# A change to a kernel

A Trainium2 kernel in raw Bass. Each change is traced through the code before it is run; then its result is given, and at the end why.

## The inputs

From the reference program:

~~~python
D_MODEL = 1024
BATCH = 1
SEQ = 512
DEPTH = 2
HEAD_DIM = 64
N_EVEN = (DEPTH + 1) // 2
N_ODD = DEPTH // 2
NORM_EPS = 1e-6
D_FF = ((8 * D_MODEL // 3 + 255) // 256) * 256
POOL_WINDOWS = (2, 4, 8, 16)
POOL_GROUPS = len(POOL_WINDOWS)
POOL_WIDTH = D_MODEL // 4
POOL_GC = POOL_WIDTH // POOL_GROUPS
ATTN_Q_HEADS = (3 * D_MODEL // 4) // HEAD_DIM
ATTN_KV_HEADS = ATTN_Q_HEADS // 3
GQA_GROUP = ATTN_Q_HEADS // ATTN_KV_HEADS
WINDOW = 128
ATTN_BLOCK = 128
ROPE_THETA = 10000.0
EVEN_IN = POOL_WIDTH + (ATTN_Q_HEADS + 2 * ATTN_KV_HEADS) * HEAD_DIM
EVEN_MIX = POOL_WIDTH + ATTN_Q_HEADS * HEAD_DIM
CONV_CH = D_MODEL // 2
CONV_K = 31
SSM_INNER = D_MODEL
SSM_HEAD_DIM = 64
SSM_HEADS = SSM_INNER // SSM_HEAD_DIM
SSM_GROUPS = 4
SSM_STATE = 128
SSM_CONV = 4
SSM_CHUNK = 128
SSM_XBC = SSM_INNER + 2 * SSM_GROUPS * SSM_STATE
ODD_IN = 2 * CONV_CH + SSM_INNER + SSM_XBC + 2 * SSM_HEADS
ODD_MIX = CONV_CH + SSM_INNER
GRID_W = 64
Q_BLOCK = 128
EPS = 1e-6
def setup_inputs(seed=0):
    out = dict(first_inputs(seed))
    for name, value in second_inputs(seed + 1).items():
        if name != "x":
            out[name + "_2"] = value
    return out
def setup_inputs(seed=0):
    import zlib
    import numpy as np
    out = dict(_drawn_inputs(seed))
    spreads = {}
    factors = {'ev_sink': 8.0,
     'cv_ln_b': 4.383,
     'ssm_conv_b': 2.782,
     'q_norm_g_2': 7.412,
     'k_norm_g_2': 7.501,
     'q_a_norm_g_2': 5.779}
    for name, (base, spread) in spreads.items():
        noise = np.random.default_rng([zlib.crc32(name.encode()), seed]).standard_normal(out[name].shape)
        drawn = base * np.exp(spread * noise) if base else spread * noise
        out[name] = jnp.asarray(drawn.astype(out[name].dtype))
    for name, factor in factors.items():
        out[name] = (out[name] * factor).astype(out[name].dtype)
    return out
~~~

## The kernel

This version passes the check below. Parts that the changes do not touch are left out, as marked.

~~~python
from contextlib import ExitStack
import concourse.bass as bass
import numpy as np
from concourse import mybir
P = 128
S = 512
D = 1024
KD = D // P
F = 2816
NF = F // P
EPS = 1e-6
RING = 6
AHEAD = 5
HALF = S // 2
# ... lines 15 to 17 left out
PIECES = 4
# ... lines 19 to 24 left out
STAT, SPREAD = 5, 6
# ... lines 26 to 29 left out
HD = 64
# ... lines 31 to 43 left out
QR, KR = 3, 2
# ... lines 45 to 50 left out
class Counts:
    def __init__(self):
        self.blocks = 0
        self.tiles = 0
# ... lines 55 to 57 left out
        self.norms = 0
        self.xr = 0
        self.xn = 0
# ... lines 61 to 66 left out
    def copy(self):
        k = Counts()
        k.blocks, k.tiles, k.hidden, k.sums, k.squares = self.blocks, self.tiles, self.hidden, self.sums, self.squares
        k.norms, k.xr, k.xn, k.units, k.heads = self.norms, self.xr, self.xn, self.units, self.heads
# ... lines 71 to 75 left out
class Chain:
    def __init__(self, eng, sem):
        self.eng, self.sem, self.n = eng, sem, 0
    def step(self, ins):
        self.n += 1
        ins.then_inc(self.sem, 1)
        return self.n
    def link(self, ins):
        self.eng.wait_ge(self.sem, self.step(ins))
def build(nc, t, stop=99):
    with ExitStack() as ctx:
        def sb(name, shape, dt=F32):
            return ctx.enter_context(nc.sbuf_tensor(name, shape, dt))
        def sem(name):
            return ctx.enter_context(nc.semaphore(name))
# ... lines 91 to 98 left out
        w_raw, = over("w_lo", ("w_raw", [P, RING, 1024], F32))
        w_lo = sb("w_lo", [P, RING, 1024], F32R)
        w_hi = sb("w_hi", [P, RING, 1024], F32R)
        ident = sb("ident", [P, P])
        meancol = sb("meancol", [P, 6])
        gains = sb("gains", [P, 20, KD])
# ... lines 105 to 107 left out
        tmp = sb("tmp", [P, 2, S])
# ... lines 109 to 134 left out
        o_sum, o_product = sqsum[:], tmp[:]
# ... lines 136 to 149 left out
        with ExitStack() as same:
            scores = [same.enter_context(nc.psum_tensor(f"scores{i}", [P, 2, S], F32)) for i in range(2)]
        bank = [ctx.enter_context(nc.psum_tensor(f"bank{i}", [P, S], F32)) for i in range(8)]
        gains_loaded, x_loaded = sem("gains_loaded"), [sem(f"x_loaded{i}") for i in range(PIECES)]
        pool_made, dve_made = sem("pool_made"), sem("dve_made")
        w_loaded = [sem(f"w_loaded{i}") for i in range(RING)]
        w_rounded, w_rest = sem("w_rounded"), sem("w_rest")
        blocks_done, acc_drained = sem("blocks_done"), sem("acc_drained")
        silu_done, hh_done, hl_done = sem("silu_done"), sem("hh_done"), sem("hl_done")
        y_squared, sum_used = sem("y_squared"), sem("sum_used")
        dve_step = sem("dve_step")
        x_ready, x_squared = sem("x_ready"), sem("x_squared")
        squares_added, c_added = sem("squares_added"), sem("c_added")
        squares_summed, std_ready = sem("squares_summed"), sem("std_ready")
        h_ready = sem("h_ready")
        rstd_ready, spread_ready = sem("rstd_ready"), sem("spread_ready")
# ... lines 166 to 171 stand in the diff
        scores_ready, rowmax_ready, probs_ready = sem("scores_ready"), sem("rowmax_ready"), sem("probs_ready")
        sums_inverted, probs_scaled = sem("sums_inverted"), sem("probs_scaled")
        turned_a, turned_b, copied_a, copied_b = sem("turned_a"), sem("turned_b"), sem("copied_a"), sem("copied_b")
        attended, head_rounded, head_split = sem("attended"), sem("head_rounded"), sem("head_split")
        a_ready, glu_done, xbc_done, z_done = sem("a_ready"), sem("glu_done"), sem("xbc_done"), sem("z_done")
        xbc_convolved, conv_tap, conv_added, conv_product = (
            sem(n) for n in ("xbc_convolved", "conv_tap", "conv_added", "conv_product"))
        dt_arg, dt_exp, dt_log, steps_ready = sem("dt_arg"), sem("dt_exp"), sem("dt_log"), sem("steps_ready")
        parts_ready = sem("parts_ready")
        centered, normed, g_silu, g_rounded, g_split = (sem(n) for n in ("centered", "normed", "g_silu", "g_rounded", "g_split"))
        cb_summed, cb_copied = sem("cb_summed"), sem("cb_copied")
        xbc_drained, xbc_begun, g_made = sem("xbc_drained"), sem("xbc_begun"), sem("g_made")
        conv_made, conv_copied = sem("conv_made"), sem("conv_copied")
        decays_spread, exps_ready, weighted = sem("decays_spread"), sem("exps_ready"), sem("weighted")
        scanned, pair_read, gated = sem("scanned"), sem("pair_read"), sem("gated")
        up_done, rstd2_ready, cn_ready = sem("up_done"), sem("rstd2_ready"), sem("cn_ready")
        gate_ready, merged, merged_rounded, merged_split = (sem(n) for n in ("gate_ready", "merged", "merged_rounded", "merged_split"))
# ... lines 189 to 193 left out
        def drained(n):
            return ACCS + n + 1
        widths = []
        rounded = [0]
        def half(h):
            return slice(h * HALF, (h + 1) * HALF)
        def load(sp, g, src):
            if g >= RING:
                sp.wait_ge(blocks_done, block_done(g - RING))
            sp.dma_start(w_raw[:, g % RING, 0:src.shape[1]], src).then_inc(w_loaded[g % RING], 16)
        def round_to(act, n):
            for g in range(rounded[0], min(n, len(widths))):
                act.wait_ge(w_loaded[g % RING], (g // RING + 1) * 16)
                act.activation(w_hi[:, g % RING, 0:widths[g]], w_raw[:, g % RING, 0:widths[g]], ACT.Copy)\
                   .then_inc(w_rounded, 1)
                rounded[0] = g + 1
        def round_ahead(act, g):
            round_to(act, g + AHEAD + 1)
        def rest_block(pool, g):
            slot, width = g % RING, widths[g]
            pool.wait_ge(w_rounded, g + 1)
            for at in range(0, width, PIECE):
                part = slice(at, min(at + PIECE, width))
                ins = pool.tensor_tensor(w_lo[:, slot, part], w_raw[:, slot, part], w_hi[:, slot, part].bitcast(F32), ALU.subtract)
            ins.then_inc(w_rest, 1)
        def three(pe, out, slot, k, hi, lo, first, last):
            wh, wl = w_hi[:, slot, k * P:(k + 1) * P], w_lo[:, slot, k * P:(k + 1) * P]
            pe.matmul(out, wh, hi, start=first, stop=False)
            pe.matmul(out, wh, lo, start=False, stop=False)
            return pe.matmul(out, wl, hi, start=False, stop=last)
        def products(pe, out, slot, hi, lo, first, last):
            for k in range(len(hi)):
                mm = three(pe, out, slot, k, hi[k], lo[k], first and k == 0, last and k == len(hi) - 1)
            mm.then_inc(blocks_done, 1)
        def sum_squares(pe, src, first, mean=0, to=STAT):
            for n in range(4):
                mm = pe.matmul(bank[to][:, n:n + 1], src[:, n * P:(n + 1) * P], meancol[:, mean:mean + 1],
                               start=first and n == 0, stop=True, skip_group_check=True)
            mm.then_inc(squares_summed, 1)
        def spread(pe, c, to=SPREAD):
            pe.wait_ge(rstd_ready, c.norms + 1)
            for n in range(4):
                mm = pe.transpose(bank[to][:, n * P:(n + 1) * P], stat[:, 1, n:n + 1].to_broadcast([P, P]), ident[:])
            mm.then_inc(spread_ready, 1)
# ... lines 238 to 240 left out
        def rstd(dve, c):
            dve.wait_ge(std_ready, c.at("std") + 1)
            dve.reciprocal(stat[:, 1, 0:4], stat[:, 0, 0:4]).then_inc(rstd_ready, 1)
            dve.wait_ge(spread_ready, c.norms + 1)
# ... lines 245 to 254 left out
        def post_spread_pe(pe, e, h):
            pe.wait_ge(rstd_ready, e.norms + 1 + h)
            for n in (2 * h, 2 * h + 1):
                mm = pe.transpose(bank[SPREAD + h][:, (n - 2 * h) * P:(n - 2 * h + 1) * P],
                                  stat[:, 1, n:n + 1].to_broadcast([P, P]), ident[:])
            mm.then_inc(spread_ready, 1)
# ... lines 261 to 264 left out
        def post_rstd_dve(dve, e, h):
            dve.wait_ge(std_ready, e.at("std") + 1 + h)
            dve.reciprocal(stat[:, 1, 2 * h:2 * h + 2], stat[:, 0, 2 * h:2 * h + 2]).then_inc(rstd_ready, 1)
        def post_end(c):
            c.norms += 2
            c.add("std", 2)
            c.squares += 2
        def tail_pe(pe, k, e, parts):
            T, g = k.tiles, k.blocks
            for h in range(2):
                pe.wait_ge(acc_drained, acc_free(T + h))
                n = 0
                for b, (hi, lo) in enumerate(parts):
                    if h == 0:
                        pe.wait_ge(w_rest, g + b + 1)
                    for q in range(len(hi)):
# ... lines 281 to 284 left out
                        mm = three(pe, bank[(T + h) % ACCS][:, 0:HALF], (g + b) % RING, q, hi[q][:, half(h)], lo[q][:, half(h)],
# ... lines 286 to 293 left out
        def tail_square_act(act, c, e, h, y=None):
            if y is not None:
                act.wait_ge(acc_drained, drained(e.tiles - 2 + h))
                src = y[:, KD - 1, half(h)]
            else:
                act.wait_ge(*((half_done, e.at("half")) if h == 0 else (blocks_done, block_done(e.blocks - 1))))
                src = bank[(e.tiles - 2 + h) % ACCS][:, 0:HALF]
            act.activation(sq[:, 1, half(h)], src, ACT.Square).then_inc(y_squared, 1)
        def tail_copy_dve(dve, e, h, y, added):
            src = bank[(e.tiles - 2 + h) % ACCS][:, 0:HALF]
            if added:
                dve.wait_ge(*((half_done, e.at("half")) if h == 0 else (blocks_done, block_done(e.blocks - 1))))
                dve.tensor_tensor(y[:, KD - 1, half(h)], y[:, KD - 1, half(h)], src, ALU.add).then_inc(acc_drained, 1)
            else:
                dve.wait_ge(y_squared, e.at("ysq") - 1 + h)
                dve.tensor_copy(y[:, KD - 1, half(h)], src).then_inc(acc_drained, 1)
        def grow_dve(dve, ch, e, gain, y, added, short, low):
            tail_copy_dve(dve, e, 0, y, added)
            post_rstd_dve(dve, e, 0)
            at = {}
            def scaled(i):
                h, k = divmod(i, KD)
                if i % KD == 0:
                    dve.wait_ge(spread_ready, e.norms + 1 + h)
                if i >= 4:
                    dve.wait_ge(x_ready, e.xr + i - 3)
                at[i] = ch.step(dve.scalar_tensor_tensor(
                    out=tmp[:, i // 2 % 2, half(i % 2)], in0=y[:, k, half(h)], scalar=gains[:, gain, k:k + 1],
                    in1=bank[SPREAD + h][:, 0:HALF], op0=ALU.mult, op1=ALU.mult))
            scaled(0)
            for i in range(2 * KD):
                h, k = divmod(i, KD)
                dve.wait_ge(dve_step, at[i])
                dve.tensor_tensor(x[:, k, half(h)], x[:, k, half(h)], tmp[:, i // 2 % 2, half(i % 2)], ALU.add)\
                   .then_inc(x_ready, 1)
                if i == (3 if added or short else 5):
                    tail_copy_dve(dve, e, 1, y, added)
                if i == (5 if short else 6):
                    post_rstd_dve(dve, e, 1)
                    dve.wait_ge(acc_drained, drained(e.tiles - 1))
                if i + 1 < 2 * KD:
# ... lines 335 to 340 stand in the diff
            c = e.copy()
            if prev is not None:
                post_end(c)
            def low(i):
                h, k = divmod(i, KD)
                dve.wait_ge(xh_ready, c.xn + i + 1)
                dve.scalar_tensor_tensor(out=xl[:, k, half(h)], in0=x[:, k, half(h)], scalar=gains[:, gain, k:k + 1],
                                         in1=xh[:, k, half(h)].bitcast(F32), op0=ALU.mult, op1=ALU.subtract)\
                   .then_inc(xl_ready, 1)
            if prev is None:
                for i in range(2 * KD):
                    low(i)
            else:
                grow_dve(dve, ch, e, *prev, low)
            dve.wait_ge(x_squared, c.at("sq") + 2 * KD)
            for k in range(1, KD):
                ins = dve.tensor_tensor(sqsum[:], work[:, 0, :] if k == 1 else sqsum[:], work[:, k, :], ALU.add)
                if k < KD - 1:
                    ch.link(ins)
                else:
                    ins.then_inc(x_added, 1)
            rstd(dve, c)
            ch.link(dve.tensor_copy(factor, bank[SPREAD][:]))
        def pre_act(act, e, gain, first, y=None, short=False):
            c, L = e.copy(), e.blocks
            if not first:
# ... lines 367 to 371 left out
            for i in range(2 * KD):
                h, k = divmod(i, KD)
                if first:
                    act.wait_ge(x_loaded[i // (2 * KD // PIECES)], 16)
                else:
                    act.wait_ge(x_ready, e.xr + i + 1)
                act.activation(xh[:, k, half(h)], x[:, k, half(h)], ACT.Copy, scale=gains[:, gain, k:k + 1])\
                   .then_inc(xh_ready, 1)
                act.activation(work[:, k, half(h)], x[:, k, half(h)], ACT.Square).then_inc(x_squared, 1)
                if i == (1 if short else 3) and not first:
# ... lines 382 to 388 stand in the diff
                if i == 2 * KD - 3:
                    round_to(act, L + FIRST)
            round_to(act, L + RING)
            std(act, c, 1)
        def pre_pe(pe, e, first, opened):
            B, T = e.blocks, e.tiles
            c = e.copy()
            if not first:
# ... lines 397 to 403 stand in the diff
                    out, slot = bank[(T + j) % ACCS][:, half(h)], (B + j) % RING
                    pe.matmul(out, w_hi[:, slot, k * P:(k + 1) * P], xh[:, k, half(h)], start=k == 0, stop=False)
                    pe.matmul(out, w_lo[:, slot, k * P:(k + 1) * P], xh[:, k, half(h)], start=False, stop=False)
            def low(i, tiles):
                h, k = divmod(i, KD)
                pe.wait_ge(xl_ready, c.xn + i + 1)
                for j in tiles:
                    out, slot = bank[(T + j) % ACCS][:, half(h)], (B + j) % RING
# ... lines 412 to 418 stand in the diff
                    post_spread_pe(pe, e, 1)
                pe.wait_ge(xh_ready, c.xn + i + 1)
                high(i, range(opened))
                for j in lows(i):
                    low(j, range(opened))
            for j in range(opened, FIRST):
                pe.wait_ge(acc_drained, acc_free(T + j))
                pe.wait_ge(w_rest, B + j + 1)
                for k in range(KD):
# ... lines 428 to 436 left out
        def pre_end(c, first):
            if not first:
                post_end(c)
                c.xr += 2 * KD
            c.norms += 1
# ... lines 442 to 445 left out
            c.xn += 2 * KD
        def square(act, c, k, src):
            if k >= 2:
                act.wait_ge(squares_added, c.at("added") + max(1, k - 2))
            act.activation(sq[:, k % 2, :], src[:, k, :], ACT.Square).then_inc(x_squared, 1)
        def add_squares(pool, c, n=KD):
            for k in range(1, n):
                pool.wait_ge(x_squared, c.at("sq") + k + 1)
                if k >= 2:
                    pool.wait_ge(squares_added, c.at("added") + k - 1)
                pool.tensor_tensor(sqsum[:], sq[:, 0, :] if k == 1 else sqsum[:], sq[:, k % 2, :], ALU.add)\
                    .then_inc(squares_added, 1)
        def norm_dve(dve, c, src, gain):
            rstd(dve, c)
            def scaled(k):
                if k >= 2:
                    dve.wait_ge(xl_ready, c.xn + k - 1)
                dve.scalar_tensor_tensor(
                    out=tmp[:, k % 2, :], in0=src[:, k, :], scalar=gain(k),
                    in1=bank[SPREAD][:], op0=ALU.mult, op1=ALU.mult).then_inc(xn_ready, 1)
            scaled(0)
            for k in range(KD):
                if k + 1 < KD:
                    scaled(k + 1)
                dve.wait_ge(xh_ready, c.xn + k + 1)
                dve.tensor_tensor(xl[:, k, :], tmp[:, k % 2, :], xh[:, k, :].bitcast(F32), ALU.subtract)\
                   .then_inc(xl_ready, 1)
            dve.wait_ge(xl_ready, c.xn + KD)
        def norm_end(c):
            c.norms += 1
            c.add("std", 1)
            c.add("sq", KD)
            c.add("added", KD - 1)
            c.squares += 1
            c.xn += KD
            c.add("xnr", KD)
        def y_act(act, c, m, y):
            act.wait_ge(sum_used, c.sums + m + 1)
            act.wait_ge(acc_drained, drained(c.tiles + m))
# ... lines 485 to 487 left out
        def tail_act(act, c, last, nblk):
            round_to(act, last + 1 + min(RING - nblk, FIRST - 1))
# ... lines 490 to 497 left out
        def out_end(c):
# ... lines 499 to 501 left out
            c.add("half", 1)
# ... lines 503 to 510 left out
        def ffn_pe(pe, c, e):
            B, T = c.blocks, c.tiles
            for j in range(FIRST, 2 * NF):
                pe.wait_ge(acc_drained, acc_free(T + j))
                pe.wait_ge(w_rest, B + j + 1)
# ... lines 516 to 527 left out
        def ffn_act(act, c, e):
            B, T, H = c.blocks, c.tiles, c.hidden
            for n in range(NF):
                for j in (2 * n, 2 * n + 1):
                    round_ahead(act, B + j)
                act.wait_ge(acc_drained, drained(T + 2 * n))
# ... lines 534 to 539 left out
        def ffn_dve(dve, ch, c):
            B, T, H = c.blocks, c.tiles, c.hidden
            for n in range(NF):
# ... lines 543 to 550 left out
                dve.wait_ge(acc_drained, drained(T + 2 * n + 1))
                dve.tensor_tensor(h[:, n % 2, :], h[:, n % 2, :], sig[:, n % 2, :], ALU.mult).then_inc(h_ready, 1)
                dve.wait_ge(hh_done, H + n + 1)
                dve.tensor_tensor(hl[:, n, :], h[:, n % 2, :], hh[:, n, :].bitcast(F32), ALU.subtract).then_inc(hl_done, 1)
# ... lines 555 to 563 left out
        def stream_sp(sp, g, arr, n, at=None, then=None):
# ... lines 565 to 568 left out
        def stream_pool(pool, g, n):
            for j in range(n):
                rest_block(pool, g + j)
        def xs_of(hi, lo, n, first=0):
            return [hi[:, first + k, :] for k in range(n)], [lo[:, first + k, :] for k in range(n)]
        def take_block(pe, c):
            g = c.blocks
            pe.wait_ge(w_rest, g + 1)
# ... lines 577 to 584 left out
        def out_pe(pe, c, e, parts, first=0):
            for m in range(first, KD - 1):
# ... lines 587 to 589 left out
        def out_act(act, c, nblk, g0, y, done=0):
            load_sqrt(act)
            for m in range(KD - 1):
                for b in range(nblk):
                    if nblk * m + b >= done:
                        round_to(act, min(g0 + nblk * m + b + AHEAD + 1, g0 + nblk * (KD - 1) + RING))
# ... lines 596 to 648 left out
        def attend_dve(dve, ch, c, units, turned):
            n = len(units)
            for s in range(n + BEHIND + 3):
                if s < n:
# ... lines 653 to 658 left out
                    if u["nsink"] is not None:
                        ch.link(dve.scalar_tensor_tensor(out=r[:, 2:4], in0=r[:, 0:2], scalar=-u["scale"], in1=u["nsink"],
                                                         op0=ALU.mult, op1=ALU.min))
                        dve.tensor_tensor(r[:, 6:8], r[:, 2:4], u["nsink"], ALU.subtract).then_inc(rowmax_ready, 1)
# ... lines 663 to 681 left out
                if 0 <= e < n and e % 4 == 3:
                    u, hd = units[e], c.heads + e // 4
                    dve.wait_ge(head_rounded, hd + 1)
                    dve.tensor_tensor(u["lo"], bank[HEADS[hd % 2]][:], u["hi"].bitcast(F32), ALU.subtract)\
                       .then_inc(head_split, 1)
        def attend_act(act, c, units, turned):
            n = len(units)
            for s in range(n + BEHIND + 2):
# ... lines 690 to 696 left out
                if s < n:
# ... lines 698 to 704 left out
                    for side in range(2):
                        scale = u["scale"] if u["col"] is None else stat[:, 0, u["col"] + side:u["col"] + side + 1]
                        ins = act.activation(pbuf[:, g % 4, side, 0:u["keys"]], scores[g % 2][:, side, 0:u["keys"]], ACT.Exp,
                                             bias=r[:, 2 + side:3 + side], scale=scale,
                                             accum_out=r[:, 4 + side:5 + side])
                    ins.then_inc(probs_ready, 1)
# ... lines 711 to 726 left out
        def even_units():
            units = []
            for j, pair in enumerate(EVEN_PAIRS):
                keys = pair[0] // 3 // 2
                for n in range(NB):
                    lo, hi = max(n - 1, 0), min(n + 1, NB - 1)
                    halves = (slice(0, HD), slice(HD, P))
                    units.append(dict(
                        q=[[e_qk[half, 2 + j, n * P:(n + 1) * P]] for half in halves],
                        k=[[e_qk[half, keys, lo * P:(hi + 1) * P]] for half in halves],
                        keys=(hi - lo + 1) * P, scale=HD ** -0.5, col=None, n=n, nsink=e_nsink[:, j, :],
                        masks=[((m - lo) * P, mask) for m, mask in ((n - 1, 0), (n + 1, 1)) if lo <= m <= hi],
                        v=[[e_v[:, keys, m * P + half.start:m * P + half.stop] for m in range(lo, hi + 1)] for half in halves],
                        hi=m_hi[:, 2 + j, :], lo=m_lo[:, 2 + j, :]))
            return units
        even_turned = [tmp, e_u[:, :, 0:S]]
# ... lines 743 to 760 left out
        def even_pe(pe, c, e):
            k = Counts()
            k.blocks = c.blocks + FIRST
            for n, (kind, i) in list(enumerate(EVEN_ORDER))[FIRST:]:
# ... lines 765 to 768 left out
                elif kind == "turn":
                    pe.wait_ge(acc_drained, acc_free(tile))
                    pe.wait_ge(acc_drained, drained(c.tiles + EVEN_ORDER.index(("val", i))))
# ... lines 772 to 784 left out
            pe.wait_ge(acc_drained, drained(c.tiles + len(EVEN_ORDER) - 1))
# ... lines 786 to 795 left out
            def pooled_part():
                pe.wait_ge(pool_split, 2)
                pe.wait_ge(w_rest, B + OPEN)
# ... lines 799 to 806 left out
        def even_act(act, c):
            g = c.blocks
            for n, (kind, i) in enumerate(EVEN_ORDER):
# ... lines 810 to 816 left out
                if kind == "grp":
                    act.wait_ge(acc_drained, drained(c.tiles + n))
                    act.activation(m_hi[:, i, :], tmp[:, i, :], ACT.Copy).then_inc(pool_rounded, 1)
# ... lines 820 to 823 left out
        def even_dve(dve, ch, c):
# ... lines 825 to 830 left out
            def tables():
                for q in range(2):
                    ch.link(dve.tensor_tensor(e_tab[:, q * S:(q + 1) * S], e_tab[:, q * S:(q + 1) * S], bank[SPREAD][:], ALU.mult))
            side = c.at("side")
            def pools(i):
                dve.wait_ge(acc_drained, drained(c.tiles + 1))
# ... lines 837 to 846 left out
                dve.tensor_tensor(e_pw[:, i, :], e_pw[:, i, :], u[:, 8:8 + S], ALU.subtract).then_inc(pooled, 1)
            for n, (kind, i) in enumerate(EVEN_ORDER):
# ... lines 849 to 861 left out
                elif kind == "rot":
# ... lines 863 to 866 left out
                    dve.tensor_tensor(tmp[:, i % 2, :], src, e_tab[:, S:2 * S], ALU.mult).then_inc(acc_drained, 1)
                    dve.wait_ge(acc_drained, drained(c.tiles + n))
                    dve.tensor_tensor(e_qk[:, i - 2, :], e_qk[:, i - 2, :], tmp[:, i % 2, :], ALU.add)\
                       .then_inc(rotated, 1)
                elif kind == "grp":
# ... lines 872 to 874 left out
                    dve.tensor_scalar(tmp[:, i, :], src, e_small[:, i:i + 1], None, ALU.mult).then_inc(acc_drained, 1)
                    dve.wait_ge(pool_rounded, i + 1)
                    dve.tensor_tensor(m_lo[:, i, :], tmp[:, i, :], m_hi[:, i, :].bitcast(F32), ALU.subtract)\
# ... lines 878 to 888 left out
            dve.wait_ge(acc_drained, drained(c.tiles + len(EVEN_ORDER) - 1))
# ... lines 890 to 898 left out
        TURNS = {s: [(q, half)] for half, first in ((0, 0), (1, 12)) for q, s in enumerate(range(first, first + 4))}
# ... lines 900 to 905 left out
        DWC = 5
# ... lines 907 to 916 left out
        def odd_pool(pool, c):
# ... lines 918 to 933 left out
            pool.wait_ge(acc_drained, drained(c.tiles + len(ORDER_ODD) - 1))
# ... lines 935 to 969 left out
        def odd_pe(pe, c, e):
# ... lines 971 to 990 left out
            pe.wait_ge(acc_drained, drained(T - 1))
# ... lines 992 to 999 left out
            for s in range(n + SCAN + 1):
# ... lines 1001 to 1023 left out
                elif s == VAR_AT:
                    pe.wait_ge(squares_added, c.at("added") + CONV_T - 1)
# ... lines 1026 to 1060 left out
            pe.wait_ge(w_rest, B + 4)
            for k4 in range(CONV_T):
                pe.wait_ge(g_split, k4 + 1)
                if k4 == 2:
                    pe.wait_ge(squares_added, k.at("added") + KD - 1)
# ... lines 1066 to 1069 left out
            for k8 in range(KD):
                pe.wait_ge(xl_ready, c.xn + k8 + 1)
# ... lines 1072 to 1080 left out
        def odd_act(act, c):
# ... lines 1082 to 1089 left out
            for at, (kind, n) in enumerate(ORDER_ODD):
# ... lines 1091 to 1104 left out
                if n < 2 * CONV_T and n % 2 == 1:
                    i = n // 2
                    act.wait_ge(acc_drained, drained(T + n))
# ... lines 1108 to 1113 left out
                elif n > 2 * CONV_T + 16:
                    i = n - 2 * CONV_T - 17
                    act.wait_ge(acc_drained, drained(T + at))
# ... lines 1117 to 1155 left out
            for i in range(CONV_T):
# ... lines 1157 to 1165 left out
                act.activation(g_hi[:, i, :], tmp[:, i % 2, :], ACT.Copy).then_inc(g_rounded, 1)
            std(act, y_k, 1)
            for j in range(KD):
                act.wait_ge(xn_ready, c.at("xnr") + j + 1)
                act.activation(xh[:, j, :], tmp[:, j % 2, :], ACT.Copy).then_inc(xh_ready, 1)
            k.tiles = T + len(ORDER_ODD)
            out_act(act, k, 2, B + LAST, o_y, 1)
        def odd_dve(dve, ch, c):
# ... lines 1174 to 1184 left out
            def tap():
# ... lines 1186 to 1190 left out
                ins = conv(dve, i, j, bank[DWC + i][:])
                if j == TAPS[-1]:
                    ins.then_inc(conv_made, 1)
# ... lines 1194 to 1197 left out
            for at, (kind, n) in enumerate(ORDER_ODD):
                src = bank[(T + at) % ACCS]
                if kind == "ta":
                    dve.wait_ge(side_done, side + 1)
                    dve.tensor_copy(o_at, src[:, 0:P]).then_inc(acc_drained, 1)
                    dve.wait_ge(acc_drained, drained(T + at))
                    dve.scalar_tensor_tensor(out=o_bt, in0=o_at, scalar=-1.0, in1=o_at, op0=ALU.mult, op1=ALU.min).then_inc(dt_arg, 1)
                    continue
                if kind == "tb":
# ... lines 1207 to 1209 left out
                    dve.wait_ge(acc_drained, drained(T + at))
# ... lines 1211 to 1219 left out
                    dve.tensor_tensor(o_r3[64:96, :], Bq, o_part[:], ALU.subtract).then_inc(parts_ready, 1)
                    continue
                if kind == "tc":
                    dve.wait_ge(side_done, side + 3)
                    dve.wait_ge(dt_log, 1)
                    dve.tensor_tensor(o_nr[:].rearrange("p a b -> p (a b)"), o_ln, src[:, 0:P], ALU.subtract).then_inc(acc_drained, 1)
                    continue
                dve.wait_ge(blocks_done, block_done(B + n))
                if n < 2 * CONV_T:
# ... lines 1229 to 1231 left out
                    if n % 2:
                        dve.wait_ge(glu_done, i + 1)
                        ins = dve.tensor_tensor(o_g[:, i, :], o_g[:, i, :], work[:, i % 2, :], ALU.mult)
                        if i < CONV_T - 1:
                            ch.link(ins)
                        else:
                            ins.then_inc(g_made, 1)
# ... lines 1239 to 1241 left out
                if n < 2 * CONV_T + 16:
                    i = n - 2 * CONV_T
                    if i >= 2:
                        dve.wait_ge(xbc_done, i - 1)
                        dve.sem_inc(acc_drained, 1)
# ... lines 1247 to 1254 left out
                    for j, (a, b, d) in ((0, (2, S, -2)), (1, (1, S, -1)), (3, (0, S - 1, 1))):
# ... lines 1256 to 1258 left out
                        ins = dve.scalar_tensor_tensor(out=o[:, a:b], in0=src[:, a + d:b + d], scalar=w(j), in1=o[:, a:b],
# ... lines 1260 to 1262 left out
                        else:
                            ins.then_inc(xbc_convolved, 1)
                elif n == 2 * CONV_T + 16:
                    dve.wait_ge(xbc_done, 16)
                    dve.sem_inc(acc_drained, 2)
                    dve.tensor_tensor(A, src[0:32, :], factor[0:32, :], ALU.mult).then_inc(acc_drained, 1)
                    dve.wait_ge(acc_drained, drained(T + at))
# ... lines 1270 to 1296 left out
            for s in range(n + SCAN + 1):
# ... lines 1298 to 1300 left out
                elif s in (MEAN_AT + 4, MEAN_AT + 5):
                    dve.wait_ge(spread_ready, c.norms + 1)
                    for i in (0, 1) if s == MEAN_AT + 4 else (2, 3):
                        dve.tensor_tensor(o_cv[:, i, :], o_cv[:, i, :], bank[1][:], ALU.subtract).then_inc(centered, 1)
# ... lines 1305 to 1307 left out
                elif s in (VAR_AT + 4, VAR_AT + 5):
                    dve.wait_ge(spread_ready, c.norms + 2)
# ... lines 1310 to 1319 left out
                for q, half in TURNS.get(s, ()):
                    dve.wait_ge(cb_summed, staged + 1)
                    dve.tensor_copy(o_xt[:, q, half * S:(half + 1) * S], bank[staged % 2][:]).then_inc(cb_copied, 1)
# ... lines 1323 to 1337 left out
            for i in range(CONV_T):
                dve.wait_ge(g_rounded, i + 1)
                dve.tensor_tensor(g_lo[:, i, :], tmp[:, i % 2, :], g_hi[:, i, :].bitcast(F32), ALU.subtract)\
# ... lines 1341 to 1343 left out
            k.norms += 2
# ... lines 1345 to 1351 left out
        CQ, KV, GK, GQ = 0, 1, 2, 3
# ... lines 1353 to 1366 left out
        def grouped_units():
            halves = (slice(0, HD), slice(HD, P))
            return [dict(q=[[b_qk[half, j, n * P:(n + 1) * P]] for half in halves], k=[[b_qk[half, 4, :]] for half in halves],
                         keys=S, col=8 * j + 2 * n, n=n, nsink=None, masks=[],
                         v=[[b_va[:, m * P + half.start:m * P + half.stop] for m in range(4)] for half in halves],
# ... lines 1372 to 1383 left out
        mix2_turned = [tmp, b_turned]
# ... lines 1385 to 1399 left out
        def mix2_end(c):
# ... lines 1401 to 1408 left out
            c.xn += QR + KR
# ... lines 1410 to 1426 left out
        def mix2_pe(pe, c, e):
# ... lines 1428 to 1448 left out
            for kind, i in ORDER2:
# ... lines 1450 to 1459 left out
                elif kind == "turn":
                    pe.wait_ge(acc_drained, acc_free(tile))
                    pe.wait_ge(acc_drained, drained(c.tiles + TILES2.index(("va", 0))))
# ... lines 1463 to 1477 left out
                elif kind in ("rot", "rotkr", "rotup"):
# ... lines 1479 to 1482 left out
                    pe.wait_ge(acc_drained, drained(c.tiles + TILES2.index(made)))
                    pe.wait_ge(tables_loaded, 48 + 32 * (c.at("tables") + 1))
                    pe.matmul(out, turn, src, start=True, stop=True).then_inc(side_done, 1)
                elif kind in ("upr", "upn"):
                    u = UPS2.index((kind, i))
                    pe.wait_ge(acc_drained, acc_free(tile))
                    if u == 0:
                        pe.wait_ge(xl_ready, c.xn + QR + KR)
                    if u % 2 == 0:
                        up_slot = take_block(pe, k)
                    for q in range(QR):
                        at = (u % 2 * QR + q) * P
                        wh, wl = w_hi[:, up_slot, at:at + P], w_lo[:, up_slot, at:at + P]
# ... lines 1496 to 1499 left out
                elif kind == "kn":
# ... lines 1501 to 1503 left out
                    for q in range(KR):
                        at = (i * KR + q) * P
                        wh, wl = w_hi[:, kn_slot, at:at + P], w_lo[:, kn_slot, at:at + P]
# ... lines 1507 to 1510 left out
                else:
# ... lines 1512 to 1515 left out
                    for q in range(KR):
                        wh, wl = (w[:, vb_slot, q * S:(q + 1) * S] for w in (w_hi, w_lo))
# ... lines 1518 to 1521 left out
            pe.wait_ge(acc_drained, drained(c.tiles + len(TILES2) - 1))
# ... lines 1523 to 1529 left out
            for m in range(KD):
# ... lines 1531 to 1536 left out
                for q, (hi, lo) in enumerate(((ya_hi, ya_lo), (yb_hi, yb_lo))):
                    pe.wait_ge(acc_drained, acc_free(k.tiles))
                    out = bank[k.tiles % ACCS][:]
                    for j in range(4):
                        at = (4 * q + j) * P
                        wh, wl = w_hi[:, slot, at:at + P], w_lo[:, slot, at:at + P]
# ... lines 1543 to 1550 left out
        def mix2_act(act, c, layer):
# ... lines 1552 to 1554 left out
            for kind, i in ORDER2:
# ... lines 1556 to 1564 left out
                if kind in ("qk", "cq", "kv"):
                    q = NORMS2.index((kind, i))
                    act.wait_ge(acc_drained, drained(T + n))
# ... lines 1568 to 1571 left out
                elif kind == "spread" and i >= RAWS:
                    for q in range(QR if i == RAWS else KR):
                        j = q if i == RAWS else QR + q
                        if q == (QR if i == RAWS else KR) - 1:
                            act.wait_ge(acc_drained, drained(T + n))
                        else:
                            act.wait_ge(cn_ready, (QR + KR - 2) * c.at("tables") + (q if i == RAWS else QR - 1 + q) + 1)
                        act.activation(c_hi[:, j, :], tmp[:, j % 2, :], ACT.Copy).then_inc(xh_ready, 1)
# ... lines 1580 to 1583 left out
            for m in range(KD):
                for q in range(2):
                    round_ahead(act, g)
                    g += 1
                    act.wait_ge(acc_drained, drained(T + 4 * m + q))
# ... lines 1589 to 1596 left out
        def mix2_dve(dve, ch, c):
# ... lines 1598 to 1600 left out
            xn = c.xn
            n, lins = -1, 0
            for kind, i in ORDER2:
                if kind == "add":
                    first, many = (0, QR) if i == CQ else (QR, KR)
                    dve.wait_ge(x_squared, c.at("sq") + first + many)
                    for q in range(first + 1, first + many):
                        ins = dve.tensor_tensor(b_sq(first), b_sq(first), b_sq(q), ALU.add)
                        if q < first + many - 1:
                            ch.link(ins)
                    ins.then_inc(c_added, 1)
# ... lines 1612 to 1646 left out
                elif kind == "spread":
# ... lines 1648 to 1650 left out
                    for q in range(many):
                        j = q if i == RAWS else QR + q
                        if j >= 2:
                            dve.wait_ge(xl_ready, xn + j - 1)
                        dve.scalar_tensor_tensor(out=tmp[:, j % 2, :], in0=c_raw[:, j, :], scalar=b_small[:, 2 + j:3 + j],
                                                 in1=src[:], op0=ALU.mult, op1=ALU.mult)\
                           .then_inc(acc_drained if q == many - 1 else cn_ready, 1)
                        dve.wait_ge(xh_ready, xn + j + 1)
                        dve.tensor_tensor(c_lo[:, j, :], tmp[:, j % 2, :], c_hi[:, j, :].bitcast(F32), ALU.subtract)\
                           .then_inc(xl_ready, 1)
                    dve.wait_ge(xl_ready, xn + j + 1)
# ... lines 1662 to 1698 left out
            for m in range(KD):
# ... lines 1700 to 1708 left out
                dve.wait_ge(acc_drained, drained(T + 4 * m + 3))
                dve.tensor_tensor(work[:, 2, :], work[:, 2, :], work[:, 3, :], ALU.add).then_inc(merged, 1)
                dve.wait_ge(merged_rounded, G + m + 1)
                dve.tensor_tensor(mm_lo[:, m, :], work[:, 2, :], mm_hi[:, m, :].bitcast(F32), ALU.subtract)\
# ... lines 1713 to 1742 left out
        def ffn2_act(act, c, e):
            B, T, H = c.blocks, c.tiles, c.hidden
            for part in range(2):
                for j in range(NH):
                    round_ahead(act, B + j)
                    act.wait_ge(acc_drained, drained(T + j))
# ... lines 1749 to 1762 left out
        def ffn2_dve(dve, ch, c):
            B, T, H = c.blocks, c.tiles, c.hidden
            for part in range(2):
                for j in range(NH):
# ... lines 1767 to 1772 left out
                    dve.tensor_tensor(hl2[:, j, :], h[:, j % 2, :], hh2[:, j, :].bitcast(F32), ALU.subtract)\
# ... lines 1774 to 1805 left out
        def _(sp):
            c = Counts()
            sp.dma_start(gains[:], t["gains"]).then_inc(gains_loaded, 16)
            for n, (kind, i) in enumerate(PHASES):
                pre_end(c, n == 0)
                if kind == "ffn":
                    ffn_sp(sp, c, i)
                elif kind == "even":
                    even_sp(sp, c)
                elif kind == "odd":
                    odd_sp(sp, c)
                elif kind == "mix2":
                    mix2_sp(sp, c, i)
                else:
                    ffn2_sp(sp, c, i)
# ... lines 1821 to 1827 stand in the diff
        def _(pool):
            c = Counts()
            pool.memset(ident[:], 0.0).then_inc(pool_made, 1)
            pool.wait_ge(pool_made, 1)
            pool.affine_select(out=ident[:], in_=ident[:], compare_op=ALU.not_equal, fill=1.0, base=0,
                               pattern=[[-1, P]], channel_multiplier=1).then_inc(pool_made, 1)
            for n, (kind, i) in enumerate(PHASES):
                pre_end(c, n == 0)
                e = ended(kind, c)
                if kind == "odd":
                    odd_pool(pool, c)
                elif kind in ("even", "mix2"):
                    before = 12 + AHEAD if kind == "even" else len(LINS2) + 4 + AHEAD
# ... lines 1841 to 1849 stand in the diff
            pe.wait_ge(pool_made, 2)
            pe.wait_ge(dve_made, 6)
            for n, (kind, i) in enumerate(PHASES):
                pre_pe(pe, c, n == 0, OPEN)
                pre_end(c, n == 0)
                e = ended(kind, c)
                if kind == "ffn":
                    ffn_pe(pe, c, e)
                elif kind == "even":
                    even_pe(pe, c, e)
# ... lines 1860 to 1863 left out
                else:
                    ffn2_pe(pe, c, e)
                c = e
            post_sums_pe(pe, c, 1)
            post_spread_pe(pe, c, 1)
        @block.scalar
        def _(act):
            c = Counts()
            for i in range(PIECES):
# ... lines 1873 to 1879 stand in the diff
                pre_end(c, n == 0)
                e = ended(kind, c)
                if kind == "ffn":
                    ffn_act(act, c, e)
                elif kind == "even":
                    even_act(act, c)
                elif kind == "odd":
                    odd_act(act, c)
                elif kind == "mix2":
# ... lines 1889 to 1891 left out
                prev = y_b if kind == "ffn2" else None
                c = e
            tail_square_act(act, c, c, 0, prev)
            post_std_act(act, c, 0)
            tail_square_act(act, c, c, 1, prev)
            post_std_act(act, c, 1)
        @block.vector
        def _(dve):
            c = Counts()
            ch = Chain(dve, dve_step)
            dve.sem_inc(acc_drained, ACCS)
            dve.sem_inc(hl_done, 2)
            dve.sem_inc(sum_used, 2)
            for n, width in enumerate((D, CONV_T * P, QR * P, KR * P)):
                dve.memset(meancol[:, n:n + 1], 1.0 / width).then_inc(dve_made, 1)
            ch.link(dve.memset(meancol[:, 4:6], 0.0))
            dve.memset(meancol[0:HD, 4:5], 1.0 / HD).then_inc(dve_made, 1)
            dve.memset(meancol[HD:P, 5:6], 1.0 / HD).then_inc(dve_made, 1)
# ... lines 1910 to 1915 stand in the diff
                pre_end(c, n == 0)
                if kind == "ffn":
                    ffn_dve(dve, ch, c)
                elif kind == "even":
                    even_dve(dve, ch, c)
                elif kind == "odd":
                    odd_dve(dve, ch, c)
                elif kind == "mix2":
                    mix2_dve(dve, ch, c)
                else:
# ... lines 1926 to 1932 stand in the diff
def columns(v):
    return v.reshape(-1, P).T
def even_table():
    f = np.float32
    inv = (f(1.0) / (f(10000.0) ** (np.arange(0, HD, 2, dtype=f) / f(HD)))).astype(f)
    ang = (inv[np.arange(P) % 32][:, None] * np.arange(S, dtype=f)[None]).astype(f)
    q, j = np.arange(P)[:, None], np.arange(P)[None]
    mask = np.concatenate([np.where(j >= q, 0, NEG), np.zeros((P, P)), np.where(j <= q, 0, NEG)], 1)
    s = np.arange(S)
# ... lines 1942 to 1944 left out
def rotation(n, width, first=0):
    r = np.zeros((n, n), np.float32)
    for p in range(first, n):
        low = (p - first) % width < width // 2
        r[p + (width // 2 if low else -width // 2), p] = -1 if low else 1
    return r
def second_table():
    f = np.float32
    row, col = np.repeat(np.arange(S // 64), 64).astype(f), np.tile(np.arange(64), S // 64).astype(f)
    def angles(dim):
        half = dim // 2
        inv = (f(10000.0) ** (-np.arange(0, half, 2, dtype=f) / f(half))).astype(f)
# ... lines 1957 to 1961 left out
def lay_out(a):
# ... lines 1963 to 1970 left out
    r["gains"] = np.ascontiguousarray(np.concatenate(g).reshape(20, KD, P).transpose(2, 0, 1))
# ... lines 1972 to 1979 left out
    for g in range(4):
        half = slice(g % 2 * HD, g % 2 * HD + HD)
        wg[half, g // 2, half] = a["ev_pool_w"][0, g]
# ... lines 1983 to 2006 left out
    ins, ups, kvs, gates, outs, smalls, fup, fdown = ([] for _ in range(8))
    for i in range(2):
        w = a["w_in_2"][i]
        kr = np.tile(w[:, 1408:1440], (1, 4))
        ins.append(tiles_of(np.concatenate([w[:, 768:1408], w[:, 512:640], w[:, a_cols], kr, w[:, 640:768]], 1)))
# ... lines 2012 to 2027 left out
    for name, parts in (("b_in", ins), ("b_up", ups), ("b_kv", kvs), ("b_gates", gates), ("b_out", outs),
# ... lines 2029 to 2042 left out
~~~

## The check

Each version is built for the chip and then run in the instruction-level simulator with its race detector on. The run must end, and the outputs must be finite and agree with the reference within bounds. A version can fail by a data race, a semaphore race, a deadlock, NaN or inf, wrong values, a read of memory that it has not written, or a refusal by the build. The simulator fills memory that was never written with NaN and refuses most reads of bytes that still belong to an earlier tile.

## Change 1, to the kernel above

~~~diff
--- before.py
+++ after.py
@@ -166,6 +166,7 @@
         xn_ready, xh_ready, xl_ready = sem("xn_ready"), sem("xh_ready"), sem("xl_ready")
         half_done, x_added = sem("half_done"), sem("x_added")
         stored = sem("stored")
+        second_rest, x_scaled, x_pooled = sem("second_rest"), sem("x_scaled"), sem("x_pooled")
         side_done, raw_copied, rotated = sem("side_done"), sem("raw_copied"), sem("rotated")
         tables_loaded, odd_loaded = sem("tables_loaded"), sem("odd_loaded")
         pooled, pool_rounded, pool_split = sem("pooled"), sem("pool_rounded"), sem("pool_split")
@@ -335,6 +336,38 @@
                     scaled(i + 1)
                 for j in lows(i):
                     low(j)
+        def last_dve(dve, e, gain, y, added):
+            tail_copy_dve(dve, e, 0, y, added)
+            post_rstd_dve(dve, e, 0)
+            def scaled(i):
+                h, k = divmod(i, KD)
+                if i % KD == 0:
+                    dve.wait_ge(spread_ready, e.norms + 1 + h)
+                if i >= 4:
+                    dve.wait_ge(*((x_ready, e.xr + i // 2 - 1) if i % 2 else (x_pooled, i // 2 - 1)))
+                dve.scalar_tensor_tensor(out=tmp[:, i // 2 % 2, half(i % 2)], in0=y[:, k, half(h)], scalar=gains[:, gain, k:k + 1],
+                                         in1=bank[SPREAD + h][:, 0:HALF], op0=ALU.mult, op1=ALU.mult).then_inc(x_scaled, 1)
+            scaled(0)
+            for i in range(2 * KD):
+                h, k = divmod(i, KD)
+                if i + 1 < 2 * KD and i != KD - 1:
+                    scaled(i + 1)
+                if i % 2:
+                    dve.wait_ge(x_scaled, i + 1)
+                    dve.tensor_tensor(x[:, k, half(h)], x[:, k, half(h)], tmp[:, i // 2 % 2, half(i % 2)], ALU.add)\
+                       .then_inc(x_ready, 1)
+                if i == 3:
+                    tail_copy_dve(dve, e, 1, y, added)
+                if i == 6:
+                    post_rstd_dve(dve, e, 1)
+                    dve.wait_ge(acc_drained, drained(e.tiles - 1))
+                if i == KD - 1:
+                    scaled(i + 1)
+        def last_pool(pool, e):
+            for i in range(0, 2 * KD, 2):
+                h, k = divmod(i, KD)
+                pool.wait_ge(x_scaled, i + 1)
+                pool.tensor_tensor(x[:, k, half(h)], x[:, k, half(h)], tmp[:, i // 2 % 2, half(i % 2)], ALU.add).then_inc(x_pooled, 1)
         def lows(i):
             return [j for j in (i - 1, i) if j >= 0 and (j < i) == (j % KD < KD - 1)]
         def pre_dve(dve, ch, e, gain, prev):
@@ -382,7 +415,7 @@
                     tail_square_act(act, c, e, 1, y)
                 if i == (3 if short else 5) and not first:
                     post_std_act(act, e, 1)
-                if i == 1:
+                if i == (3 if first else 1):
                     round_to(act, L + OPEN)
                 if i == KD:
                     round_to(act, L + (FIRST if first else FIRST - 1))
@@ -397,7 +430,8 @@
                 post_end(c)
             for j in range(opened):
                 pe.wait_ge(acc_drained, acc_free(T + j))
-            pe.wait_ge(w_rest, B + opened)
+            if not first:
+                pe.wait_ge(w_rest, B + opened)
             def high(i, tiles):
                 h, k = divmod(i, KD)
                 for j in tiles:
@@ -412,7 +446,17 @@
                     mm = pe.matmul(out, w_hi[:, slot, k * P:(k + 1) * P], xl[:, k, half(h)], start=False, stop=k == KD - 1)
                     if i == 2 * KD - 1:
                         mm.then_inc(blocks_done, 1)
-            for i in range(2 * KD):
+            STEP = 2 * KD // PIECES
+            for piece, tiles in ((0, (0, 1)), (1, (0, 1)), (0, (2,)), (1, (2,)), (2, (0, 1, 2)), (3, (0, 1, 2))) if first else ():
+                for j in tiles:
+                    if piece == 0:
+                        pe.wait_ge(w_rest, B + j + 1)
+                    for i in range(piece * STEP, (piece + 1) * STEP):
+                        pe.wait_ge(xh_ready, c.xn + i + 1)
+                        high(i, [j])
+                    for i in range(piece * STEP, (piece + 1) * STEP):
+                        low(i, [j])
+            for i in range(0 if first else 2 * KD):
                 if i == SUMS_B and not first:
                     post_sums_pe(pe, e, 1)
                 if i == SPREAD_B and not first:
@@ -1821,7 +1865,7 @@
                 END[kind](c)
             for i in range(2 * KD):
                 h, k = divmod(i, KD)
-                sp.wait_ge(x_ready, c.xr + i + 1)
+                sp.wait_ge(*((x_ready, c.xr + i // 2 + 1) if i % 2 else (x_pooled, i // 2 + 1)))
                 sp.dma_start(t["out"][:, k, half(h)], x[:, k, half(h)]).then_inc(stored, 16)
             sp.wait_ge(stored, 16 * 2 * KD)
         @block.gpsimd
@@ -1841,9 +1885,15 @@
                     stream_pool(pool, c.blocks, before)
                     attend_pool(pool, c, even_units() if kind == "even" else grouped_units() + latent_units())
                     stream_pool(pool, c.blocks + before, e.blocks - c.blocks - before)
+                elif n == 0:
+                    rest_block(pool, 0)
+                    pool.wait_ge(second_rest, 1)
+                    pool.sem_inc(w_rest, 1)
+                    stream_pool(pool, 2, e.blocks - 2)
                 else:
                     stream_pool(pool, c.blocks, e.blocks - c.blocks)
                 c = e
+            last_pool(pool, c)
         @block.tensor
         def _(pe):
             c = Counts()
@@ -1873,7 +1923,7 @@
                 h, q = divmod(i, PIECES // 2)
                 piece = slice(q * KD // 2, (q + 1) * KD // 2)
                 act.dma_start(x[:, piece, half(h)], t["x"][:, piece, half(h)]).then_inc(x_loaded[i], 16)
-            round_to(act, 3)
+            round_to(act, 2)
             prev = None
             for n, (kind, i) in enumerate(PHASES):
                 pre_act(act, c, ROWS[kind, i], n == 0, prev, n > 0 and PHASES[n - 1][0] in SHORT)
@@ -1910,6 +1960,10 @@
             dve.wait_ge(gains_loaded, 16)
             for r in (1, 5, 7, 11):
                 ch.link(dve.tensor_scalar(gains[:, r, :], gains[:, r, :], 0.5, None, ALU.mult))
+            dve.wait_ge(w_rounded, 2)
+            for at in (0, S):
+                ins = dve.tensor_tensor(w_lo[:, 1, at:at + S], w_raw[:, 1, at:at + S], w_hi[:, 1, at:at + S].bitcast(F32), ALU.subtract)
+            ins.then_inc(second_rest, 1)
             prev = None
             for n, (kind, i) in enumerate(PHASES):
                 pre_dve(dve, ch, c, ROWS[kind, i], prev)
@@ -1926,7 +1980,7 @@
                     ffn2_dve(dve, ch, c)
                 END[kind](c)
                 prev = ROWS[kind, i] + 1, {"odd": o_y, "ffn2": y_b}.get(kind, y), kind == "ffn2", kind in SHORT
-            grow_dve(dve, ch, c, *prev, lambda i: None)
+            last_dve(dve, c, *prev[:3])
 def tiles_of(w):
     K, N = w.shape
     return np.ascontiguousarray(w.reshape(K // P, P, N // P, P).transpose(2, 1, 0, 3).reshape(N // P, P, K))
~~~

### Trace

1. Hunks in order:
 - New semaphores `second_rest`, `x_scaled`, `x_pooled`.
 - `last_dve`/`last_pool` split the last residual add: odd i on Vector, even i on GpSimd; they touch `x`, `tmp`, banks 6 and 7.
 - `pre_act`: in the first phase, block 2 is rounded at i == 3.
 - `pre_pe`: the first phase loses the bulk `w_rest` wait and gets piecewise loops.
 - SP store waits alternate between two semaphores.
 - GpSimd, n == 0: `rest_block(0)`, a wait, `sem_inc(w_rest, 1)`, then blocks from 2.
 - ACT starts with `round_to(act, 2)`.
 - Vector makes the rest of block 1.
 - The final call becomes `last_dve`.

2. `last_dve` slots. `scaled(i)` writes `tmp[:, i // 2 % 2, half(i % 2)]`, so i and i-4 share bytes. i=4 waits `x_pooled` 1, which is the add of i=0. i=5 waits `x_ready` e.xr+1, the add of i=1. i=15 waits e.xr+6, the sixth odd add, i=11. i=14 waits `x_pooled` 6, i=10. Every reuse is covered.

3. Does Vector stall itself? At i=3, `scaled(4)` needs GpSimd's add 0, which needs `x_scaled` 1 from `scaled(0)`. At i=4, `scaled(5)` needs add 1, already issued at i=1. At i=7 the add is issued before `scaled(8)`, after `post_rstd_dve(dve, e, 1)` at i=6, so PE's second spread can proceed. No cycle appears. The half-1 copy at i == 3 waits for ACT's `y_squared` or PE's blocks, neither depending on the adds.

4. Consumers of the sums. SP waits `c.xr + i // 2 + 1` for odd i: i=1 gives +1, i=15 gives +8, matching eight odd adds. Even i: 1 through 8 from GpSimd. The add order is ascending on each engine. GpSimd operands `x` and `tmp` are SBUF; bank 6/7 is read by Vector only, so the ban on GpSimd in PSUM is respected. Different cores never read each other's output here, since each add is elementwise.

5. First-phase PE order. STEP = 16/4 = 4. Tiles 0 and 1 run i=0..3 then 4..7; tile 2 does the same; pieces 2 and 3 follow for all three. Does `start=k == 0` at i=8 clear a live group? The Trainium skill's PSUM page says a first matmul clears the bits of the whole bank on its quadrants. Half 0 of each tile has its last `low(7)` with `stop` before piece 2 begins, so nothing live is cleared. `blocks_done` rises at i=15 for j=0, 1, 2 in order. The value of OPEN is on an omitted line; the initial `round_to(act, 3)` being replaced agrees with 3.

6. Does delayed rounding starve PE? ACT rounds block 2 after its i=3 activations, needing only `w_loaded`. PE's tile 2 waits `w_rest` 3, which follows `w_rounded` 3. `low(i)` on Vector waits only on `xh_ready`. ACT and Vector wait for nothing of PE here.

7. Vector's block 1. It waits `w_rounded` 2, so ACT has read `w_raw` slot 1 and written `w_hi` slot 1. `over("w_lo", ...)` lays `w_raw` on `w_lo`; the subtraction is in place, elementwise, in halves 0..511 and 512..1023. Reload of slot 1 is block 7, gated by `blocks_done`. PE's path to these bytes is `second_rest`, then GpSimd, then `w_rest`.

8. GpSimd's start:
 `rest_block(pool, 0)`
 `pool.wait_ge(second_rest, 1)`
 `pool.sem_inc(w_rest, 1)`.
 The first increments `w_rest` through its last subtraction's completion. The `sem_inc` has no engine work. What holds it until block 0's subtraction has completed? `second_rest` depends on `w_rounded` 2 and Vector's own two instructions, not on GpSimd. `rest_block(0)` waits only `w_rounded` 1 and has no completion wait after it. The Trainium skill, on PSUM, says a sequencer-only increment waits for earlier instructions to be dispatched, not to complete.

9. Is that visible? PE now executes `pe.wait_ge(w_rest, B + j + 1)` with B=0, j=0, thus `w_rest` >= 1, and then `high(0, [0])` reads `w_lo` slot 0. Either increment can bring the count to 1. If `sem_inc` comes first, PE reads slot 0 while GpSimd may still be overwriting `w_raw` bytes. The removed wait for `opened` blocks would have needed block 2's completion too, which follows block 0 on the same queue; now the low threshold exposes it. The gap is not wide: GpSimd takes about 2.6 cycles per element for two inputs, near 2.2 µs for 1024, while Vector starts one rounding later and needs about 1.4 µs. Timing alone does not close it.

10. Is there a precedent that orders such an increment? In `odd_dve`, `dve.sem_inc(acc_drained, 1)` follows `xbc_done`, which comes by way of Vector's own `xbc_convolved`; its prior work is therefore known complete. Here no such return path exists.

11. Remaining block counts: `stream_pool(pool, 2, e.blocks - 2)` covers 2 to e.blocks-1, and `w_rest` reaches 2 before it, so later thresholds keep their meaning. `x_scaled` and `x_pooled` each have one incrementing engine.

12. Weighing: the tail split, PSUM groups and block-1 bytes hold. The unclosed place is `w_rest` >= 1, which can be met by a `sem_inc` unordered with block 0's completion. The forecast is a semaphore race there. The doubt is whether the increment is treated as in order behind GpSimd's subtraction, in which case the version would pass.

Verdict before the run: it fails with a semaphore race (chance of passing: 45 in 100).

### Result

The version failed with a semaphore race.

~~~text
SemaphoreRace: Pool (I-1240) increments semaphore 114:w_rest from 1 to 2 and is not ordered after PE (I-4342)'s wait for it >= 1, which can be met by Pool (I-1238) (incremented it to 1) and also by this update: on hardware the wait may pass after either.
~~~

## Trying a fix

Steps 8 and 9 found this. Pool I-1238 is the last subtraction of `rest_block(pool, 0)`, I-1240 is `pool.sem_inc(w_rest, 1)`, and PE's I-4342 waits for `w_rest` >= 1. Pool must see block 0's own increment before it adds block 1's.

~~~diff
--- before.py
+++ after.py
@@ -1889,4 +1889,5 @@
                     rest_block(pool, 0)
                     pool.wait_ge(second_rest, 1)
+                    pool.wait_ge(w_rest, 1)
                     pool.sem_inc(w_rest, 1)
                     stream_pool(pool, 2, e.blocks - 2)
~~~

At the new wait only block 0's subtraction can have raised `w_rest`, so `sem_inc` is ordered after the increment that PE's wait for 1 counts. The count still reaches 2 before block 2, and thresholds stay unchanged. Block 0's subtraction depends only on `w_rounded` 1, so the wait adds no cycle. The remaining risk is a second fault, hidden until now, in the piecewise PE loops or the split last add; the trace found both sound. Chance of passing: 85 in 100.

The patched version passed the check.

The simulator accepts the order of block 0's increment, then the bare one; the patched version was not run on a chip. The patch cures the fault and keeps Vector's share of the work. It gives up issuing block 2's subtractions before block 0's have completed. A wait for `w_rest` 1 on Vector before its block-1 subtractions would order the same pair, but Vector's subtractions could then start only after GpSimd's for block 0 had completed. No run tested the other hunks alone.

## Why change 1 failed

The rule that decides the case: a wait that one increment can meet must not also be one that a second increment, unordered with the first, can meet in its place. The Trainium skill's PSUM page gives the hardware ground: a sequencer-only semaphore operation waits only for the dispatch of earlier engine work.

Before the change, the printed `rest_block` tied each increment to a subtraction, and PE waited for all the opened blocks at once.

The trace in hindsight. Steps 8 and 9 decided the verdict and hold: `second_rest` does not depend on block 0, and PE's threshold of 1 can be met by either increment. Step 9's times recount: 2.6 × 1024 / 1.2 is about 2.2 µs and 2 × (512 + 151) / 0.96 about 1.4 µs. Step 10's route for `xbc_done` rests on left-out lines, and it says too much: the printed wait is for `i - 1`, so it does not show the convolution just before it complete. Steps 5 and 6 rest on the unprinted value of `OPEN`. The result settles step 12's doubt: the checker does not treat the `sem_inc` as ordered behind GpSimd's subtraction. The pass of the patched version shows no other fault in the simulator; the trace named none.

To carry over. When a bare `sem_inc` is added to a counting semaphore that engine instructions also increment, and a consumer waits for a count that it could reach in place of an earlier increment, check that the `sem_inc` is ordered after the increments which that wait counts, or after the wait itself. A wait on the issuer, as here, is one way; a chain through another engine is another.
